# A change to a kernel

A Trainium2 kernel in Tile. Each change is traced through the code before it is run; then its result is given, and at the end why.

## The inputs

From the reference program:

~~~python
D_MODEL = 2048
BATCH = 1
SEQ = 256
DEPTH = 2
CHUNK = 64
EPS = 1e-6
HG_HEADS = 8
HG_DK = 128
HG_DV = 128
HG_WIDTH = HG_HEADS * HG_DV
HG_COLS = (HG_HEADS * HG_DK, HG_HEADS * HG_DK, HG_WIDTH, HG_WIDTH)
RW_HEADS = 16
RW_N = 64
RW_WIDTH = RW_HEADS * RW_N
RW_DECAY_LORA = 64
RW_AAA_LORA = 64
RW_GATE_LORA = 160
RW_GN_EPS = 64e-5
RW_COLS = (RW_WIDTH, RW_WIDTH, RW_WIDTH, RW_DECAY_LORA, RW_AAA_LORA, RW_GATE_LORA)
ML_HEADS = 4
ML_DQK = 128
ML_DV = 256
ML_GATE_CAP = 15.0
ML_COLS = (ML_HEADS * ML_DQK, ML_HEADS * ML_DQK, ML_HEADS * ML_DV, ML_HEADS, ML_HEADS, ML_HEADS * ML_DV)
MB_HEADS = 16
MB_HEADDIM = 64
MB_D_INNER = MB_HEADS * MB_HEADDIM
MB_D_STATE = 128
MB_GROUPS = 2
MB_CONV = 4
MB_XBC = MB_D_INNER + 2 * MB_GROUPS * MB_D_STATE
MB_COLS = (MB_D_INNER, MB_XBC, MB_HEADS)
E_IN_EVEN = sum(HG_COLS) + sum(RW_COLS)
E_IN_ODD = sum(ML_COLS) + sum(MB_COLS)
MIX_WIDTH_EVEN = HG_WIDTH + RW_WIDTH
MIX_WIDTH_ODD = ML_HEADS * ML_DV + MB_D_INNER
~~~

The reference program's inputs, by name, type and shape:

~~~text
x: float32 [1, 256, 2048]
norm_mix: float32 [2, 2048]
norm_ffn: float32 [2, 2048]
norm_final: float32 [2048]
w_in_even: float32 [1, 2048, 7456]
w_out_even: float32 [1, 2048, 2048]
hg_lb_table: float32 [2, 1024]
hg_norm: float32 [1, 1024]
rw_mu: float32 [1, 3360]
rw_w0: float32 [1, 1024]
rw_w2: float32 [1, 64, 1024]
rw_a0: float32 [1, 1024]
rw_a2: float32 [1, 64, 1024]
rw_g2: float32 [1, 160, 1024]
rw_k_k: float32 [1, 1024]
rw_k_a: float32 [1, 1024]
rw_r_k: float32 [1, 16, 64]
rw_ln_w: float32 [1, 1024]
rw_ln_b: float32 [1, 1024]
w_in_odd: float32 [1, 2048, 5656]
w_out_odd: float32 [1, 2048, 2048]
ml_i_bias: float32 [1, 4]
ml_f_bias: float32 [1, 4]
ml_norm: float32 [1, 1024]
mb_conv_w: float32 [1, 4, 1536]
mb_conv_b: float32 [1, 1536]
mb_dt_bias: float32 [1, 16]
mb_A_log: float32 [1, 16]
mb_D: float32 [1, 16]
mb_norm: float32 [1, 1024]
ffn_w_up: float32 [2, 2048, 11264]
ffn_w_down: float32 [2, 5632, 2048]
~~~

## The kernel

This version passes the check below. Parts that the changes do not touch are left out, as marked.

~~~python
import math
from contextlib import ExitStack
import numpy as np
import concourse.bacc as bacc
import concourse.bass as bass
import concourse.tile as tile
from concourse import bass_utils, mybir
from concourse.masks import make_identity
from concourse._compat import with_exitstack
F32 = mybir.dt.float32
F32R = mybir.dt.float32r
U32 = mybir.dt.uint32
# ... lines 13 to 15 left out
PSUM = bass.MemoryType.PSUM
P = 128
S = 256
D = 2048
KT = D // P
DFF = 5632
WK = 2
FWK = 2
# ... lines 24 to 30 stand in the diff
               b=10, B=11, bt=11, K=12, kt=12, Bg=13, X32=13, Y32=13.5, Kg=14, y=14)
QUAD_COL = dict(inv=0, gap=8, sm=16, var=24, z=32, tmp=96, sh=160, rhs0=544, rhs1=672, st1=800, st2=928, st3=1056,
# ... lines 33 to 38 stand in the diff
HG_F = 1024
HG_I = 2048
HG_G = 3072
RW0 = 4096
RW_L = RW0 + 3072
# ... lines 44 to 49 left out
class Arena:
    def __init__(self, *tiles):
        self.tiles, self.used = list(tiles), 0
        self.tile = self.tiles.pop(0)
    def take(self, shape):
        n = math.prod(shape[1:])
        if self.used + n > self.tile.shape[1]:
            self.tile, self.used = self.tiles.pop(0), 0
        v = self.tile[0:shape[0], self.used:self.used + n]
# ... lines 59 to 64 stand in the diff
        self.n = 0
        ep = lambda *x, **k: ctx.enter_context(tc.tile_pool(*x, **k))
        self.const = Arena(self.t(ep(name="const", bufs=1), [P, 1344], "const"))
        self.act_pool = ep(name="act", bufs=10)
        self.wp = ep(name="wts", bufs=2)
        self.small = self.stage = ep(name="small", bufs=2)
# ... lines 71 to 77 stand in the diff
        return pool.tile(shape, dt, tag=tag, name=f"{tag}_{self.n}", **kw)
    def bank(self):
        return self.t(self.pm, [P, 512], "m")
    def mul(self, out, a, b):
        self.nc.vector.tensor_tensor(out=out, in0=a, in1=b, op=ALU.mult)
# ... lines 83 to 86 left out
    def stt(self, out, a, s, b, op0, op1):
        self.nc.vector.scalar_tensor_tensor(out=out, in0=a, scalar=s, in1=b, op0=op0, op1=op1)
    def ts(self, out, a, s1, op0, s2=None, op1=None):
        if op1 is None:
            self.nc.vector.tensor_scalar(out=out, in0=a, scalar1=s1, scalar2=None, op0=op0)
        else:
            self.nc.vector.tensor_scalar(out=out, in0=a, scalar1=s1, scalar2=s2, op0=op0, op1=op1)
    def act(self, out, a, f, **k):
        self.nc.scalar.activation(out=out, in_=a, func=f, **k)
# ... lines 96 to 99 left out
    def mm(self, out, lhsT, rhs, start=True, stop=True):
        self.nc.tensor.matmul(out, lhsT, rhs, start=start, stop=stop)
# ... lines 102 to 123 left out
    def even_masks(self, c):
# ... lines 125 to 131 left out
        for tl, m, n in ((self.bd, 64, 64), (self.b8, 8, 8), (self.e8, 8, 1), (self.e32, 32, 1)):
# ... lines 133 to 135 left out
        for m in (1, 2, 4, 8, 16, 32, 64):
            tl = self.t(c, [P, P], f"lev{m}")
# ... lines 138 to 142 left out
    def even_masks_2(self, c):
        nc = self.nc
        up = self.t(c, [P, P], "up2")
        def fold(tag, x, n, o=None):
            o = self.t(c, [P, n], tag) if o is None else o
            nc.vector.tensor_reduce(out=o, in_=x.rearrange("p (j n) -> p n j", n=n), axis=AX.X, op=ALU.add)
            return o
        self.upsi = self.t(c, [P, 2, 64], "upsi")
        self.up4 = self.t(c, [P, 4, 64], "up4")
        self.mul(up, self.up, self.bd)
        fold("upi", up, 64, self.upsi[:, 1])
        self.sub(up, up, self.ident)
        fold("ups", up, 64, self.upsi[:, 0])
        self.mul(up, up, self.b8)
        fold("up8", up, 64, self.up4[:, 0])
        for i, m in enumerate((8, 16, 32)):
            fold("lev", self.lev[m], 64, self.up4[:, i + 1])
        self.id8 = fold("id8", self.ident, 8)
        self.m8, self.m32 = fold("m8", self.e8, 4), fold("m32", self.e32, 2)
    def same_block(self, v, size, keep, first=0):
        nb, n = v.shape[1:]
        pat = lambda x: [[x, nb], [0, n]]
        self.nc.gpsimd.affine_select(out=v, in_=v, compare_op=ALU.is_ge, fill=0.0, base=-first,
# ... lines 166 to 172 stand in the diff
        col = self.t(self.const, [P, P], "col" + tag)
# ... lines 174 to 180 stand in the diff
        ps = self.bank()
        self.tr(ps[:, 0:P], stage)
        nc.vector.tensor_copy(out=col, in_=ps[:, 0:P])
        cols = {n: col[:, o:o + rows] for (n, _, rows, _), o in zip(parts, off.values())}
        cols["all_" + tag] = col
        return cols
    def load_columns(self):
        a = self.a
        f = lambda ap: ap.rearrange("(r c) -> r c", c=P)
        self.c = {}
        self.c.update(self.columns("a", [
            ("norm_mix", a["norm_mix"].rearrange("l (r c) -> (l r) c", c=P), 32, P),
            ("norm_ffn", a["norm_ffn"].rearrange("l (r c) -> (l r) c", c=P), 32, P),
            ("hg_norm", f(a["hg_norm"][0]), 8, P),
            ("hg_lb", a["hg_lb_table"].rearrange("l (r c) -> (l r) c", c=P), 16, P),
# ... lines 196 to 202 stand in the diff
        self.c.update(self.columns("b", [
            ("mu", f(a["rw_mu"][0, 0:3328]), 26, P),
            ("mut", a["rw_mu"][0:1, 3328:3360], 1, 32),
            ("w0", f(a["rw_w0"][0]), 8, P),
            ("a0", f(a["rw_a0"][0]), 8, P),
            ("k_k", f(a["rw_k_k"][0]), 8, P),
            ("k_a", f(a["rw_k_a"][0]), 8, P),
# ... lines 210 to 220 stand in the diff
    def weight_tiles(self):
        return [self.t(self.wp, [P, WK, 512], tag, F32 if tag == "raw" else F32R, bufs=n) for tag, n in RING.items()]
    def weights(self, src):
        n, c = src.shape[1:]
        raw, hi, lo = (t[:, :, 0:n * c] for t in self.weight_tiles())
        for i in range(n):
            self.nc.sync.dma_start(raw[:, :, i * c:(i + 1) * c], src[:, i, :].rearrange("(k p) c -> p k c", p=P))
        self.split(hi, lo, raw)
        return hi, lo
    def weights_ahead(self, src, n, pool):
        raw = self.t(pool, [P, n * WK, 512], "raw", bufs=FRAW)
        self.nc.sync.dma_start(raw, src.rearrange("(k p) c -> p k c", p=P))
        for i in range(n):
# ... lines 234 to 244 stand in the diff
                if g % (FWK * WK) == 0:
                    parts = self.weights_ahead(w[r:r + FWK * WK * P, c0:c0 + 512], FWK, pool)
                hi, lo = next(parts)
            for j in range(WK):
                xh, xl = xt(ks[g + j])
                first, last = g + j == 0, g + j == nk - 1
                for t in range(2):
                    sl = slice(t * P, (t + 1) * P)
                    self.mm(ps[t], xh[:, sl], hi[:, j, :], start=first, stop=False)
                    self.mm(ps[t], xh[:, sl], lo[:, j, :], start=False, stop=False)
                    self.mm(ps[t], xl[:, sl], hi[:, j, :], start=False, stop=last)
                    yield
        return ps
    def bulk_b(self, xt, w):
        ncol = w.shape[1] * w.shape[2]
        nb = (ncol + P - 1) // P
        ps = [self.t(self.ps, [P, 2, S], "b") for _ in range((nb + 1) // 2)]
        for g in range(0, KT, WK):
            hi, lo = self.weights(w[g * P:(g + WK) * P])
            for j in range(WK):
                xh, xl = xt(g + j)
                first, last = g + j == 0, g + j == KT - 1
                for b in range(nb):
                    n = min(P, ncol - b * P)
                    o = ps[b // 2][0:n, b % 2, :]
                    cs = slice(b * P, b * P + n)
                    self.mm(o, hi[:, j, cs], xh, start=first and b % 2 == 0, stop=False)
                    self.mm(o, hi[:, j, cs], xl, start=False, stop=False)
                    self.mm(o, lo[:, j, cs], xh, start=False, stop=last and (b % 2 == 1 or b == nb - 1))
                    if b % 2 == 1 or b == nb - 1:
                        yield
        return ps
    def flow(self, bulk, lanes, ratio):
        self.queue = {k: [] for k in lanes}
        self.active = {k: [] for k in lanes}
        self.left = {}
        rest = {}
        credit = 0.0
        while bulk is not None or self.busy():
            for k, n in lanes.items():
                q, act = self.queue[k], self.active[k]
                while q and len(act) < n:
                    act.append(q.pop(0))
                for g in list(act):
                    if rest.get(id(g)):
                        rest[id(g)] -= 1
                        continue
                    got = next(g, self)
                    if got is self:
                        act.remove(g)
                        rest.pop(id(g), None)
                    elif got:
                        rest[id(g)] = got
            credit += ratio
            while bulk is not None and (credit >= 1.0 or not self.busy()):
                credit = max(credit - 1.0, 0.0)
                if next(bulk, self) is self:
                    bulk = None
    def busy(self):
        return any(self.queue.values()) or any(self.active.values())
    def put(self, kind, group, task):
        self.left[group] = self.left.get(group, 0) + 1
        def counted():
            yield from task
            self.left[group] -= 1
        self.queue[kind].append(counted())
    def wait(self, *groups):
        while any(self.left.get(g) for g in groups):
            yield
    def run_all(self, g):
        while True:
            try:
                next(g)
            except StopIteration as e:
                return e.value
    def slot(self, dt=F32):
        return self.t(self.act_pool, [P, 8, S], "act", dt)
    def halves(self):
        return self.slot(F32R), self.slot(F32R)
    def at(self, halves):
        return lambda k: tuple(x[:, k % 8, :] for x in halves[k // 8])
# ... lines 326 to 330 left out
    def norm_stats(self, tag):
        nc = self.nc
        ss = self.t(self.small, [P, 2, 4], "ss")
        for cb in range(4):
            for t in range(2):
                junk = self.t(self.stage, [P, 512], "xs")
                self.act(junk, self.h[t][:, cb * 512:(cb + 1) * 512], AF.Square, accum_out=ss[:, t, cb:cb + 1])
        r = self.t(self.small, [P, 2], "rs")
# ... lines 339 to 356 stand in the diff
                gb = g[:, cb * 4:cb * 4 + 4].unsqueeze(2).broadcast_to([P, 4, P])
                self.mul(xs, ps.rearrange("p (j t) -> p j t", t=P), gb)
# ... lines 359 to 365 stand in the diff
            dg = self.t(self.small, [P, P], "diag")
            self.ts(dg, self.ident, rstd[:, t:t + 1], ALU.mult)
            self.mm(ps[:, t * P:(t + 1) * P], self.ones, dg)
        bc = self.t(self.small, [P, S], "rstdbc", bufs=1)
        self.nc.scalar.copy(out=bc, in_=ps[:, 0:S])
        return bc
# ... lines 372 to 378 stand in the diff
            both = self.slot(F32R)
            hi, lo = both[:, 0:4], both[:, 4:8]
# ... lines 381 to 387 stand in the diff
    def ffn(self, l):
        up, dn = self.a["ffn_w_up"][l], self.a["ffn_w_down"][l]
        xt, rstd = self.normed_t(self.c["norm_ffn"][:, l * 16:(l + 1) * 16])
        with self.tc.tile_pool(name=f"ffn{l}", bufs=2) as fp:
            for blocks in ((0, 1, 2, 3), (4, 5, 6, 7), (8, 9, 10)):
                halves = [self.halves() for _ in range((len(blocks) + 1) // 2)]
                for i, b in enumerate(blocks):
                    pg = self.run_all(self.bulk_a(xt, up, b * 512, list(range(KT)), pool=fp))
                    sg = self.t(fp, [P, 2, 512], "sg")
                    for t in range(2):
                        self.act(sg[:, t, :], pg[t], AF.Silu, scale=rstd[:, t:t + 1])
                    pu = self.run_all(self.bulk_a(xt, up, DFF + b * 512, list(range(KT)), pool=fp))
                    for t in range(2):
# ... lines 401 to 407 left out
                        sl = (slice(None), slice(o, o + 4), slice(t * P, (t + 1) * P))
                        self.split(*(v[sl] for v in halves[i // 2]), pv)
                gt = self.at(halves)
                ks = list(range(4 * len(blocks)))
                for cb in range(4):
                    ps = self.run_all(self.bulk_a(gt, dn, cb * 512, ks, rows0=blocks[0] * 512, pool=fp))
                    for t in range(2):
                        hs = self.h[t][:, cb * 512:(cb + 1) * 512]
                        self.add(hs, hs, ps[t])
    def lerp(self, out, ps, r, n=P):
# ... lines 418 to 446 stand in the diff
            q, j = divmod(p, 2)
            if j == 0:
                yield from self.wait(f"rw{q - AHEAD}")
# ... lines 450 to 503 stand in the diff
            self.nc.tensor.matmul(out[s], lhsT[s], rhs[s], start=start, stop=stop)
    def T(self, tag, shape=(P, S), bufs=2):
        return self.t(self.mx, list(shape), tag, bufs=bufs)
    def quad_tile(self, tag, shape):
        at = int(QUAD_AT[tag] * 512) if tag in QUAD_AT else QUAD + QUAD_COL[tag]
        v = self.lane[0:shape[0], at:at + math.prod(shape[1:])]
        names = "abcd"[:len(shape) - 1]
        return v.rearrange(f"p ({' '.join(names)}) -> p {' '.join(names)}", **dict(zip(names, shape[1:])))
    def rwkv_quad(self, q, r, k, v):
        nc, c = self.nc, self.c
        CM, W = (P, 8, 64), (P, 2 * S)
        T = lambda tag, shape=W: self.quad_tile(tag, shape)
        ps2 = slice(q * 2, q * 2 + 2)
        flat = lambda x: x.rearrange("p c n -> p (c n)")
        sg, aa, gate = (flat(x[:, ps2, :]) for x in (self.sg, self.aa, self.gate))
        V8 = lambda x: x.rearrange("p (c t) -> p c t", t=64)
        pairs = lambda x: x.rearrange("p (j c) t -> p j c t", j=2)
        halves = lambda x: ((q * 2 + j, x[:, j * S:(j + 1) * S]) for j in range(2))
        col = lambda n, p: c[n][:, p:p + 1]
        C4, C8 = range(4), range(8)
        by = lambda x, n: x.unsqueeze(1).broadcast_to([P, n] + list(x.shape[1:]))
        bank8 = lambda: self.bank().rearrange("p (c t) -> p c t", t=64)
        rows = [slice(h * 64, (h + 1) * 64) for h in range(2)]
        def heads(out, lhsT, rhs, cs=C8):
            for ch in cs:
                self.both(out[:, ch, :], lhsT[:, ch, :], rhs[:, ch, :])
        def turned(x, cs=C8):
            ps = bank8()
            for ch in cs:
                for s in rows:
                    self.mm(ps[s, ch, :], x[s, ch, :], self.ident[s, s])
# ... lines 535 to 541 stand in the diff
        self.stt(k2, k2, 1.0, k, ALU.add, ALU.mult)
        for p, x in halves(bon):
            js = slice((p - q * 2) * S, (p - q * 2 + 1) * S)
            self.stt(x, r[:, js], col("r_k", p), k2[:, js], ALU.mult, ALU.mult)
        yield 1
        ps = self.bank()
        for t in C4:
            self.mm(ps[:, t * 2:t * 2 + 2], sq[:, t * P:(t + 1) * P], self.bd[:, 0:P:64])
        inv = T("inv", (P, 8))
        self.ts(inv, ps[:, 0:8], 1e-24, ALU.max)
# ... lines 552 to 559 left out
        self.act(V8(E), R8, AF.Exp, scale=KAPPA)
# ... lines 561 to 566 left out
        self.act(AR, AR, AF.Exp, scale=-KAPPA)
        self.act(gap, gap, AF.Exp, scale=-KAPPA)
        ps = self.bank()
# ... lines 570 to 577 left out
        ps = self.bank()
# ... lines 579 to 584 left out
        nc.scalar.copy(out=vt, in_=turned(V8(v)))
# ... lines 586 to 599 left out
        for j in range(2):
            js = slice(j * 4, j * 4 + 4)
# ... lines 602 to 606 left out
        for j in range(2):
            js = slice(j * 4, j * 4 + 4)
# ... lines 609 to 623 left out
        for n in range(1, 7):
            w = 7 - n
            self.mul(tmp[:, :, 0:w], sh[:, n - 1, :, n + 1:8], z[:, :, n:n + 1].broadcast_to([P, 8, w]))
# ... lines 627 to 630 left out
        for n, o in (("Bg", bt), ("Kg", kt)):
            nc.scalar.copy(out=part(o), in_=part(turned(turns[n], C3)))
        yield
        X, Y, Y64 = T("X32", (P, 8, 32)), T("Y32", (P, 8, 32)), T("Y", (P, 8, 2, 32))
# ... lines 635 to 642 stand in the diff
        for i, m in enumerate((8, 16, 32)):
            yield
            ps = self.bank()[:, 0:S].rearrange("p (c n) -> p c n", n=32)
            heads(ps, M4[:, i + 1], X)
            y = T("y", (P, 8, 32))
            nc.scalar.copy(out=y, in_=ps)
            yield
            ps = self.bank()[:, 0:S].rearrange("p (c n) -> p c n", n=32)
# ... lines 651 to 661 left out
        def chunk(x, ch):
            return pairs(x)[:, :, ch, :]
        def summed(ch, *terms):
            ps = self.bank()[:, 0:P].rearrange("p (j t) -> p j t", j=2)
            for i, (lhsT, rhs) in enumerate(terms):
                for j in range(2):
                    self.both(ps[:, j, :], lhsT[:, j * 4 + ch, :], rhs(j), start=i == 0 and j == 0,
                              stop=i == len(terms) - 1 and j == 1)
            return ps
        own = lambda x, ch: lambda j: x[:, j * 4 + ch, :]
        state = lambda ch: lambda j: st[ch][:, j, :]
# ... lines 673 to 684 stand in the diff
                st[ch + 1] = T(f"st{ch + 1}", (P, 2, 64))
                if ch:
                    sd = T("sd", (P, 2, 64))
                    self.mul(sd, st[ch], gap[:, :, ch:ch + 1].broadcast_to([P, 2, 64]))
                    self.add(st[ch + 1], sd, pst)
# ... lines 690 to 692 left out
        po = bank8()
        for i in C8:
            j, ch = divmod(i, 4)
# ... lines 696 to 702 left out
        self.sub(o, po, sm.unsqueeze(2).broadcast_to(list(CM)))
# ... lines 704 to 708 left out
        yield 1
        self.mul(o, o, var.unsqueeze(2).broadcast_to(list(CM)))
        yield 1
        oc = T("oc")
# ... lines 713 to 719 stand in the diff
        nc, c, mx, T = self.nc, self.c, self.mx, self.T
        lt = c["hg_lb"]
        mxx, e0, e1, lb, oml = (self.t(self.wk, [P, 8], f"lb{i}") for i in range(5))
        nc.vector.tensor_tensor(out=mxx, in0=lt[:, 0:8], in1=lt[:, 8:16], op=ALU.max)
        self.sub(e0, lt[:, 0:8], mxx)
        self.sub(e1, lt[:, 8:16], mxx)
        self.act(e0, e0, AF.Exp)
        self.act(e1, e1, AF.Exp)
        self.add(e1, e0, e1)
# ... lines 729 to 739 stand in the diff
        vs = self.slot().rearrange("p (i t h) s -> p i t (h s)", i=2, t=2)
        self.vv, sg = vs[:, 0], vs[:, 1]
# ... lines 742 to 760 stand in the diff
        k = f
        L, en = (self.T("he", (P, 2, S), 3) for _ in range(2))
        self.act(L, f, AF.Abs)
        self.act(L, L, AF.Exp, scale=-1.0)
# ... lines 765 to 778 stand in the diff
        T = lambda tag, shape=W, bufs=1: self.T(tag, shape, bufs)
        flat = lambda x: x.rearrange("p h s -> p (h s)")
# ... lines 781 to 793 stand in the diff
            mid = V(b)[:, :, m - 1:m].broadcast_to([P, 2 * S // (2 * m), m])
            self.sub(V(e)[:, :, 0:m], mid, V(b)[:, :, 0:m])
            self.sub(V(e)[:, :, m:2 * m], V(b)[:, :, m:2 * m], mid)
            self.act(e, e, AF.Exp)
# ... lines 798 to 803 left out
        ps = self.bank()[:, 0:16].rearrange("p (a n) -> p a n", n=4)
# ... lines 805 to 808 left out
        for m in (1, 2, 4, 8, 16, 32, 64):
            nh = P // (2 * m)
            ps = self.bank()[:, 0:S].rearrange("p (a j r) -> p a j r", a=4, r=m)
            ef = flat(e)
            for a in range(4):
                half = ef.rearrange("p (j r) -> p j r", r=2 * m)[:, a * nh:(a + 1) * nh, m:2 * m]
                self.mm(ps[:, a], ef[:, a * P:(a + 1) * P], half)
            mask = self.lev[m].bitcast(U32).rearrange("p (j r) -> p j r", r=2 * m)[:, :, m:2 * m]
            nc.vector.copy_predicated(out=own.rearrange("p a (j r) -> p a j r", r=2 * m)[:, :, :, m:2 * m],
# ... lines 818 to 823 stand in the diff
                self.sub(e[:, :, lo], b[:, :, P - 1:P].broadcast_to([P, 2, P]), b[:, :, lo])
                self.act(e[:, :, hi], b[:, :, hi], AF.Exp)
                self.act(e[:, :, lo], e[:, :, lo], AF.Exp)
                self.mul(e[:, :, hi], e[:, :, hi], q[:, :, hi])
                self.mul(e[:, :, lo], e[:, :, lo], k[:, :, lo])
            yield
        ps = self.bank()[:, 0:S].rearrange("p (h t) -> p h t", t=P)
        for h in range(2):
            self.mm(ps[:, h, :], e[:, h, 0:P], e[:, h, P:S])
        cross = T("hcr", (P, 2, P))
        nc.scalar.copy(out=cross, in_=ps)
        yield
        po = self.bank().rearrange("p (h t s) -> p h t s", h=2, t=2)
# ... lines 837 to 842 left out
        sq, on = (T("he", (P, 2, 2, P), 3) for _ in range(2))
# ... lines 844 to 851 left out
        ps = self.bank().rearrange("p (h t s) -> p h t s", h=2, t=2)
# ... lines 853 to 856 left out
    def gate_consts(self):
        nc, a, c = self.nc, self.a, self.const
        self.gb = self.t(c, [80, 1], "gb")
        nc.gpsimd.memset(self.gb, 0.0)
        self.alog = self.t(c, [80, 1], "alog")
        nc.gpsimd.memset(self.alog, 0.0)
        col = lambda x: x.rearrange("o c -> c o")
        nc.sync.dma_start(self.gb[0:4], col(a["ml_i_bias"]))
        nc.sync.dma_start(self.gb[32:36], col(a["ml_f_bias"]))
        nc.sync.dma_start(self.gb[64:80], col(a["mb_dt_bias"]))
        nc.sync.dma_start(self.alog[64:80], col(a["mb_A_log"]))
        self.dcol = self.t(c, [P, 16], "dcol")
        nc.sync.dma_start(self.dcol, a["mb_D"].broadcast_to([P, 16]))
# ... lines 870 to 872 left out
        raw, hi, lo = (t.rearrange("p k c -> p (k c)")[:, 0:640].rearrange("p (k c) -> p k c", c=80)
                       for t in self.weight_tiles())
# ... lines 875 to 880 left out
    def gates(self, xt, bc, wk, rowp, cols):
        nc = self.nc
        ps = self.t(self.ps, [P, 2, S], "b")
# ... lines 884 to 893 left out
        T = lambda tag, rows=80: self.t(wk, [rows, S], tag)
# ... lines 895 to 908 left out
        self.act(e, e, AF.Exp, scale=-1.0)
# ... lines 910 to 927 left out
        lf, m, F = T("lf", 4), T("m", 4), T("F", 4)
# ... lines 929 to 945 left out
        ar = rowp[64:80]
# ... lines 947 to 952 left out
        ps = self.bank()
# ... lines 954 to 956 left out
        self.rows = [self.t(self.mx, [P, S], f"row{i}", F32R, bufs=1) for i in range(2)]
        self.split(*self.rows, rowp)
        self.pick = self.t(self.mx, [P, P], "pick", F32R, bufs=1)
        nc.scalar.copy(out=self.pick, in_=self.ident)
        self.cols = cols
    def odd_layer(self):
        c = self.c
        w = self.a["w_in_odd"][0]
        xt, rstd = self.normed_t(c["norm_mix"][:, 16:32])
        bc = self.rstd_rows(rstd)
        with self.tc.tile_pool(name="mix1", bufs=2) as mx:
            self.mx = mx
            wk = self.wk = Arena(self.t(mx, [P, 3608], "kept", bufs=1))
# ... lines 970 to 972 left out
    def odd_bulk(self, xt, w, rstd, bc, rowp, cols):
        nc, c, mx = self.nc, self.c, self.mx
        wide = lambda x: x.rearrange("p (t a) s -> p t (a s)", t=2)
        sz = wide(self.slot())
        scratch = Arena(*(self.slot().rearrange("p k s -> p (k s)") for _ in range(3)))
        xbc = self.t(self.wk, [P, 4, S], "xbc")
        def gate(cb):
# ... lines 980 to 985 left out
        x, ml = wide(self.slot()), wide(self.slot())
        qk = self.slot()
        for g in (2, 0, 1):
            ps = yield from self.bulk_b(xt, w[:, MB_X + g * 512:MB_X + (g + 1) * 512].unsqueeze(1))
            xs = xbc if g == 2 else self.t(mx, [P, 4, S], "xs")
            for b in range(2):
                cv = self.t(mx, [P, 2, S], "cv")
                self.scaled(cv, ps[b], bc)
                for j in range(2):
# ... lines 995 to 998 left out
                    for n in range(1, 4):
                        self.stt(y[:, n:S], cv[:, j, 0:S - n], wc(3 - n), y[:, n:S], ALU.mult, ALU.add)
                    self.act(xs[:, b * 2 + j, :], y, AF.Silu, bias=c["conv_b"][:, i:i + 1])
            if g < 2:
                for t in range(2):
                    ps = self.bank()
                    for j in range(4):
                        self.tr(ps[:, j * P:(j + 1) * P], xs[:, j, t * P:(t + 1) * P])
                    nc.scalar.copy(out=x[:, t, g * 512:(g + 1) * 512], in_=ps)
                self.put("m", "mb", self.mamba(x, xbc, sz, g))
        yield from self.mlstm(xt, w, rstd, bc, ml, qk)
# ... lines 1010 to 1019 stand in the diff
        ps = self.bank()
        self.mm(ps[:, 0:S], bm[:, 0:P], cm)
        self.mm(ps[:, S:S + P], bm[:, P:S], cm[:, P:S])
        cb = self.t(mx, [P, 3, P], "cb")
        self.mul(cb[:, 0, :], ps[:, 0:P], self.up)
        nc.scalar.copy(out=cb[:, 1, :], in_=ps[:, P:S])
        self.mul(cb[:, 2, :], ps[:, S:S + P], self.up)
        yield
        py = [self.bank().rearrange("p (h c) -> p h c", c=64) for _ in range(2)]
        for i in range(8):
# ... lines 1030 to 1034 left out
            hs = slice(h * 64, (h + 1) * 64)
# ... lines 1036 to 1055 left out
        for j in range(4):
# ... lines 1057 to 1060 left out
            self.act(sz[:, :, k * P:(k + 1) * P], ps.rearrange("p (t s) -> p t s", s=P), AF.Identity,
                     scale=c["mb_norm"][:, k:k + 1])
    def pair_decays(self, row):
        ps = self.bank()[:, 0:S]
# ... lines 1065 to 1067 left out
        col = lambda t: self.cols[:, t, row:row + 1]
# ... lines 1069 to 1073 left out
        nc, c, mx, cols = self.nc, self.c, self.mx, self.cols
        q, k = qk[:, 0:4, :], qk[:, 4:8, :]
        for o, c0 in ((q, 0), (k, 512)):
# ... lines 1077 to 1085 left out
        for cb in range(2):
# ... lines 1087 to 1097 left out
    def mlstm_head(self, h, q, k, v, og, em):
        nc, c, mx, cols = self.nc, self.c, self.mx, self.cols
# ... lines 1100 to 1102 left out
        ps = self.bank()
# ... lines 1104 to 1107 left out
        po = [self.bank()[:, 0:257] for _ in range(2)]
# ... lines 1109 to 1125 left out
        on = self.t(mx, [P, 2, 256], "mlon")
        for t in range(2):
            self.stt(on[:, t, :], po[t][:, 0:256], ss[:, t:t + 1], og[:, t, h * 256:(h + 1) * 256],
                     ALU.mult, ALU.mult)
        yield
        for j in range(2):
            ps = self.bank()[:, 0:S]
            for t in range(2):
                self.tr(ps[:, t * P:(t + 1) * P], on[:, t, j * P:(j + 1) * P])
            kb = h * 2 + j
            self.act(og[:, :, kb * P:(kb + 1) * P], ps.rearrange("p (t s) -> p t s", s=P), AF.Identity,
                     scale=c["ml_norm"][:, kb:kb + 1])
# ... lines 1138 to 1145 stand in the diff
        self.ffn(0)
        self.odd_layer()
        with self.tc.tile_pool(name="fin", bufs=1) as fp:
            gb = self.t(fp, [P, D], "gb")
            self.nc.sync.dma_start(gb, self.a["norm_final"].unsqueeze(0).broadcast_to([P, D]))
            self.ffn(1)
            self.final(gb)
    def final(self, gb):
        nc = self.nc
        rstd = self.norm_stats("f")
        ov = self.out.rearrange("(t p) d -> p t d", p=P)
        cs = [slice(i * 512, (i + 1) * 512) for i in range(4)]
# ... lines 1158 to 1184 left out
~~~

## The check

Each version is built for the chip and then run in the instruction-level simulator with its race detector on. The run must end, and the outputs must be finite and agree with the reference within bounds. A version can fail by a data race, a semaphore race, a deadlock, NaN or inf, wrong values, a read of memory that it has not written, or a refusal by the build. The simulator fills memory that was never written with NaN and refuses most reads of bytes that still belong to an earlier tile. Tile gives a tile its slot at its first write; tiles of one tag take their slots in the order in which the code first writes them, while other ready work may be reordered; a deadlock over slots is found when the kernel is built.

## Change 1, to the kernel above

~~~diff
--- before.py
+++ after.py
@@ -24,7 +24,7 @@
 FRAW = 3
 RING = dict(raw=3, whi=3, wlo=3)
 AHEAD = 2
-ORDER = 'hpphhpphpphpph'
+ORDER = 'hlpphpphhpphpph'
 EVEN_RATIO = 3.0
 ODD_RATIO = 3.0
 QUAD_AT = dict(bon=0, AR=1, kka=3, mrb=3, vt=4, E=5, mak=5, o=5, invw=6, sq=6, kk=7, M4=7, Y=7, oc=7, sqk=8, u=8, k2=9,
@@ -33,6 +33,7 @@
                 sd=1184)
 QUAD = 15 * 512
 LANE = QUAD + 1312
+LORA = 3 * 1024 + 6 * 256
 EPS = 1e-6
 RW_GN_EPS = 64e-5
 KAPPA = math.exp(-0.5)
@@ -59,6 +60,14 @@
         self.used += n
         names = "abcd"[:len(shape) - 1]
         return v.rearrange(f"p ({' '.join(names)}) -> p {' '.join(names)}", **dict(zip(names, shape[1:])))
+class Ring:
+    def __init__(self, tile, n, size):
+        self.views = [tile[:, i * size:(i + 1) * size] for i in range(n)]
+    def take(self, shape):
+        v = self.views.pop(0)
+        self.views.append(v)
+        names = "abcd"[:len(shape) - 1]
+        return v.rearrange(f"p ({' '.join(names)}) -> p {' '.join(names)}", **dict(zip(names, shape[1:])))
 class Trunk:
     def __init__(self, ctx, tc, a, out):
         self.ctx, self.tc, self.nc, self.a, self.out = ctx, tc, tc.nc, a, out
@@ -71,7 +80,7 @@
         self.ps = ep(name="psb", bufs=4, space=PSUM)
         self.pm = ep(name="psm", bufs=4, space=PSUM)
     def t(self, pool, shape, tag, dt=F32, bufs=None):
-        if isinstance(pool, Arena):
+        if isinstance(pool, (Arena, Ring)):
             return pool.take(shape)
         self.n += 1
         kw = {} if bufs is None else {"bufs": bufs}
@@ -166,7 +175,7 @@
                                      pattern=pat(-size), channel_multiplier=1)
         self.nc.gpsimd.affine_select(out=v, in_=v, compare_op=ALU.is_ge, fill=0.0, base=first + keep - 1,
                                      pattern=pat(size), channel_multiplier=-1)
-    def columns(self, tag, parts):
+    def columns(self, tag, parts, queue):
         nc = self.nc
         stage = self.t(self.small, [P, P], "diag")
         nc.gpsimd.memset(stage, 0.0)
@@ -174,7 +183,7 @@
         r = 0
         off = {}
         for name, ap, rows, width in parts:
-            nc.sync.dma_start(stage[r:r + rows, 0:width], ap)
+            queue.dma_start(stage[r:r + rows, 0:width], ap)
             off[name] = r
             r += rows
         assert r <= P
@@ -196,7 +205,7 @@
             ("ml_norm", f(a["ml_norm"][0]), 8, P),
             ("mb_norm", f(a["mb_norm"][0]), 8, P),
             ("conv_b", f(a["mb_conv_b"][0]), 12, P),
-        ]))
+        ], self.nc.scalar))
     def load_more_columns(self):
         a = self.a
         f = lambda ap: ap.rearrange("(r c) -> r c", c=P)
@@ -210,11 +219,11 @@
             ("r_k", a["rw_r_k"][0].rearrange("(r h) c -> r (h c)", h=2), 8, P),
             ("ln_w", f(a["rw_ln_w"][0]), 8, P),
             ("ln_b", f(a["rw_ln_b"][0]), 8, P),
-        ]))
+        ], self.nc.sync))
         self.c["mu"] = self.c["all_b"][:, 0:27]
         self.c.update(self.columns("c", [
             ("conv_w", a["mb_conv_w"][0].rearrange("j (r c) -> (j r) c", c=P), 48, P),
-        ]))
+        ], self.nc.sync))
     def split(self, hi, lo, src):
         self.nc.scalar.copy(out=hi, in_=src)
         self.sub(lo, src, hi)
@@ -234,11 +243,11 @@
             hi, lo = (self.t(self.wp, [P, WK, 512], tag, F32R, bufs=RING[tag]) for tag in ("whi", "wlo"))
             self.split(hi, lo, raw[:, i * WK:(i + 1) * WK, :])
             yield hi, lo
-    def bulk_a(self, xt, w, c0, ks, rows0=0, pool=None):
+    def bulk_a(self, xt, w, c0, ks, rows0=0, pool=None, rows=None):
         ps = [self.t(self.ps, [P, 512], "b") for _ in range(2)]
         nk = len(ks)
         for g in range(0, nk, WK):
-            r = rows0 + g * P
+            r = rows0 + g * P if rows is None else rows[g]
             if pool is None:
                 hi, lo = self.weights(w[r:r + WK * P, c0:c0 + 512].unsqueeze(1))
             else:
@@ -339,18 +348,13 @@
         nc.vector.tensor_reduce(out=r, in_=ss, axis=AX.X, op=ALU.add)
         self.rsqrt(r, 1.0 / D, EPS)
         return r
-    def normed_t(self, g, scaled=False):
+    def normed_t(self, g):
         halves = [self.halves() for _ in range(2)]
-        rstd = self.norm_stats("n") if scaled else None
         for cb in range(4):
             xh, xl = halves[cb // 2]
             for t in range(2):
                 ps = self.bank()
                 src = self.h[t][:, cb * 512:(cb + 1) * 512]
-                if scaled:
-                    hs = self.t(self.stage, [P, 512], "xs")
-                    self.act(hs, src, AF.Identity, scale=rstd[:, t:t + 1])
-                    src = hs
                 for j in range(4):
                     self.tr(ps[:, j * P:(j + 1) * P], src[:, j * P:(j + 1) * P])
                 xs = self.t(self.stage, [P, 4, P], "xs")
@@ -359,7 +363,7 @@
                 o = cb % 2 * 4
                 sl = (slice(None), slice(o, o + 4), slice(t * P, (t + 1) * P))
                 self.split(xh[sl], xl[sl], xs)
-        return self.at(halves), rstd if scaled else self.norm_stats("n")
+        return self.at(halves), self.norm_stats("n")
     def rstd_rows(self, rstd):
         ps = self.bank()
         for t in range(2):
@@ -372,7 +376,8 @@
     def scaled(self, out, ps, bc):
         nb = out.shape[1]
         self.mul(out, ps[:, 0:nb, :], bc.unsqueeze(1).broadcast_to([P, nb, S]))
-    def out_proj(self, w, mix, rows0, n=8):
+    def out_proj(self, w, mix, rows):
+        n = len(rows)
         if n == 8:
             hi, lo = self.halves()
         else:
@@ -381,7 +386,7 @@
         for k in range(0, n, 2):
             self.split(*(x[:, k:k + 2, :].rearrange("p k (t s) -> p k t s", s=P) for x in (hi, lo)), mix(k))
         for cb in range(4):
-            ps = yield from self.bulk_a(lambda k: (hi[:, k, :], lo[:, k, :]), w, cb * 512, list(range(n)), rows0=rows0)
+            ps = yield from self.bulk_a(lambda k: (hi[:, k, :], lo[:, k, :]), w, cb * 512, list(range(n)), rows=rows)
             for t in range(2):
                 hs = self.h[t][:, cb * 512:(cb + 1) * 512]
                 self.add(hs, hs, ps[t])
@@ -418,29 +423,29 @@
         self.act(out, ps, AF.Identity, scale=self.omu[0:n, r:r + 1])
         self.stt(out[:, 1:S], ps[:, 0:S - 1], self.c["mu"][0:n, r:r + 1], out[:, 1:S], ALU.mult, ALU.add)
     def even_layer(self):
-        nc, a, c = self.nc, self.a, self.c
-        w = a["w_in_even"][0]
+        c = self.c
+        w = self.a["w_in_even"][0]
         with ExitStack() as es:
             pool = lambda name, n: es.enter_context(self.tc.tile_pool(name=name, bufs=n))
             masks = pool("masks", 1)
-            with self.tc.tile_pool(name="start", bufs=6) as self.stage:
-                xt, _ = self.normed_t(c["norm_mix"][:, 0:16], scaled=True)
+            mx = self.mx = pool("mix0", 1)
+            self.lane = self.t(mx, [P, LANE], "lane")
+            self.wk = Arena(self.t(mx, [P, 600], "masks2"))
+            self.stage = Ring(self.lane[:, LORA:], 6, 512)
+            xt, self.rstd = self.normed_t(c["norm_mix"][:, 0:16])
             self.stage = self.small
-            self.load_more_columns()
-            self.gate_consts()
+            self.bc = self.rstd_rows(self.rstd)
             self.masks()
             self.even_masks(Arena(self.t(masks, [P, 1684], "masks")))
-            self.omu = self.t(self.const, [P, 27], "omu")
-            self.ts(self.omu, c["mu"], -1.0, ALU.mult, 1.0, ALU.add)
-            self.sg, self.aa, self.gate = (self.slot() for _ in range(3))
-            with self.tc.tile_pool(name="lora", bufs=1) as lp:
-                self.lora(xt, w, *(self.slot().rearrange("p k s -> p (k s)") for _ in range(2)),
-                          self.t(lp, [P, 3, S], "lora"))
-            mx = self.mx = pool("mix0", 1)
-            wk = self.wk = Arena(self.t(mx, [P, 600], "masks2"))
-            self.even_masks_2(wk)
-            self.lane = self.t(mx, [P, LANE], "lane")
-            self.flow(self.even_bulk(xt, w), dict(rw=1, hg=1), EVEN_RATIO)
+            self.flow(self.even_bulk(xt, w), dict(rw=1, hg=1, lo=1), EVEN_RATIO)
+    def even_consts(self):
+        self.load_more_columns()
+        self.gate_consts()
+        self.even_masks_2(self.wk)
+        self.omu = self.t(self.const, [P, 27], "omu")
+        self.ts(self.omu, self.c["mu"], -1.0, ALU.mult, 1.0, ALU.add)
+        self.half_rstd = self.t(self.small, [P, 2], "halfrs", bufs=1)
+        self.ts(self.half_rstd, self.rstd, 0.5, ALU.mult)
     def even_bulk(self, xt, w):
         wr = w[:, RW0:RW_L].rearrange("d (i c) -> d i c", i=3)
         def pair(p):
@@ -450,54 +455,71 @@
                 self.rkv = self.T("rkv", (P, 3, 2, S), AHEAD)
             rkv = self.rkv
             ps = yield from self.bulk_b(xt, wr[:, :, p * P:(p + 1) * P])
+            u = self.T("rkvs", (P, 3, S), 1)
+            for i in range(2):
+                self.scaled(u[:, i * 2:min(i * 2 + 2, 3), :], ps[i], self.bc)
             for i in range(3):
-                self.lerp(rkv[:, i, j, :], ps[i // 2][:, i % 2, :], i * 8 + p)
+                self.lerp(rkv[:, i, j, :], u[:, i, :], i * 8 + p)
             if j == 1:
+                yield from self.wait("lo")
                 self.put("rw", f"rw{q}", self.rwkv_quad(q, *(rkv[:, i].rearrange("p j s -> p (j s)") for i in range(3))))
         hg = self.hgrn(xt, w)
         pairs = iter(range(8))
         for x in ORDER:
             if x == "p":
                 yield from pair(next(pairs))
+            elif x == "l":
+                yield from self.lora(xt, w)
             else:
                 yield from next(hg)
         self.load_x()
         wo = self.a["w_out_even"][0]
         half = lambda v: v.rearrange("p t (j s) -> p j t s", s=P)
-        def rw(i):
-            yield from self.wait(f"rw{i * 2}", f"rw{i * 2 + 1}")
-            yield from self.out_proj(wo, lambda k: self.gate[:, i * 4 + k:i * 4 + k + 2, :].rearrange(
-                "p k (t s) -> p k t s", s=P), 1024 + i * 512, 4)
-        yield from rw(0)
-        for i in range(2):
-            yield from self.wait(f"hg{i * 2}", f"hg{i * 2 + 1}")
-            yield from self.out_proj(wo, lambda k: half(self.hgo[i])[:, k:k + 2], i * 512, 4)
-        yield from rw(1)
-    def lora(self, xt, w, s0, s1, s2):
+        hgo = lambda k: half(self.hgo[k // 4])[:, k % 4:k % 4 + 2]
+        rwo = lambda k: self.gate[:, k:k + 2, :].rearrange("p k (t s) -> p k t s", s=P)
+        yield from self.wait("rw0", "rw1", "hg0", "hg1")
+        yield from self.out_proj(wo, lambda k: rwo(k) if k < 4 else hgo(k - 4),
+                                 [1024 + k * P for k in range(4)] + [k * P for k in range(4)])
+        yield from self.wait("hg2", "hg3")
+        yield from self.out_proj(wo, lambda k: hgo(k + 4), [512 + k * P for k in range(4)])
+        yield from self.wait("rw2", "rw3")
+        yield from self.out_proj(wo, lambda k: rwo(k + 4), [1536 + k * P for k in range(4)])
+    def lora(self, xt, w):
         nc, a, c = self.nc, self.a, self.c
-        wa, g2 = s0[:, 0:1024], s0[:, 1024:2048]
-        g2t, tl, gl, gt = s1[0:32, 0:1024], s2[:, 0, :], s2[:, 1, :], s2[0:32, 2, :]
+        self.sg, self.aa, self.gate = (self.slot() for _ in range(3))
+        ar = Arena(self.lane)
+        wa, g2, g2t = (self.t(ar, [P, 1024], x) for x in ("wa", "g2", "g2t"))
+        tl, gl, gt = (self.t(ar, [P, S], x) for x in ("tl", "gl", "gt"))
+        u = self.t(ar, [P, 2, S], "u"), self.t(ar, [P, 1, S], "u2")
+        assert ar.used == LORA
+        g2t, gt = g2t[0:32], gt[0:32]
         nc.sync.dma_start(wa[0:64], a["rw_w2"][0])
         nc.sync.dma_start(wa[64:128], a["rw_a2"][0])
         nc.sync.dma_start(g2, a["rw_g2"][0, 0:128])
         nc.sync.dma_start(g2t, a["rw_g2"][0, 128:160])
-        ps = self.run_all(self.bulk_b(xt, w[:, RW_L:RW_L + 288].unsqueeze(1)))
-        self.lerp(tl, ps[0][:, 0, :], 24)
+        ps = yield from self.bulk_b(xt, w[:, RW_L:RW_L + 288].unsqueeze(1))
+        self.scaled(u[0], ps[0], self.bc)
+        self.mul(u[1][0:32, 0, :], ps[1][0:32, 0, :], self.bc[0:32])
+        self.lerp(tl, u[0][:, 0, :], 24)
         self.act(tl[0:64], tl[0:64], AF.Tanh)
-        self.lerp(gl, ps[0][:, 1, :], 25)
+        self.lerp(gl, u[0][:, 1, :], 25)
         self.act(gl, gl, AF.Sigmoid)
-        self.lerp(gt, ps[1][0:32, 0, :], 26, n=32)
+        self.lerp(gt, u[1][0:32, 0, :], 26, n=32)
         self.act(gt, gt, AF.Sigmoid)
-        for p in range(8):
-            pw, pa, pg = (self.bank()[:, 0:S] for _ in range(3))
-            cs = slice(p * P, (p + 1) * P)
-            self.mm(pw, wa[0:64, cs], tl[0:64])
-            self.mm(pa, wa[64:128, cs], tl[64:128])
-            self.act(self.sg[:, p, :], pw, AF.Sigmoid, bias=c["w0"][:, p:p + 1])
-            self.act(self.aa[:, p, :], pa, AF.Sigmoid, bias=c["a0"][:, p:p + 1])
-            self.mm(pg, g2[:, cs], gl, stop=False)
-            self.mm(pg, g2t[:, cs], gt, start=False)
-            nc.scalar.copy(out=self.gate[:, p, :], in_=pg)
+        def gates():
+            for p in range(8):
+                yield
+                pwa = self.bank().rearrange("p (i s) -> p i s", i=2)
+                pg = self.bank()[:, 0:S]
+                cs = slice(p * P, (p + 1) * P)
+                self.mm(pwa[:, 0, :], wa[0:64, cs], tl[0:64])
+                self.mm(pwa[:, 1, :], wa[64:128, cs], tl[64:128])
+                self.mm(pg, g2[:, cs], gl, stop=False)
+                self.mm(pg, g2t[:, cs], gt, start=False)
+                self.act(self.sg[:, p, :], pwa[:, 0, :], AF.Sigmoid, bias=c["w0"][:, p:p + 1])
+                self.act(self.aa[:, p, :], pwa[:, 1, :], AF.Sigmoid, bias=c["a0"][:, p:p + 1])
+                nc.scalar.copy(out=self.gate[:, p, :], in_=pg)
+        self.put("lo", "lo", gates())
     def both(self, out, lhsT, rhs, start=True, stop=True):
         for h in range(2):
             s = slice(h * 64, (h + 1) * 64)
@@ -535,7 +557,7 @@
             return ps
         kk, sq, k2, bon = T("kk"), T("sqk"), T("k2"), T("bon")
         for p, x in halves(kk):
-            self.ts(x, k[:, (p - q * 2) * S:(p - q * 2 + 1) * S], col("k_k", p), ALU.mult)
+            self.act(x, k[:, (p - q * 2) * S:(p - q * 2 + 1) * S], AF.Copy, scale=col("k_k", p))
         self.act(sq, kk, AF.Square)
         for p, x in halves(k2):
             self.ts(x, self.aa[:, p, :], -1.0, ALU.add, col("k_a", p), ALU.mult)
@@ -635,8 +657,8 @@
         self.mul(Y.rearrange("p c (j n) -> p c j n", n=8), z.unsqueeze(2).broadcast_to([P, 8, 4, 8]),
                  self.m8.unsqueeze(1).unsqueeze(3).broadcast_to([P, 8, 4, 8]))
         def widened():
-            self.mul(Y64, Y.unsqueeze(2).broadcast_to([P, 8, 2, 32]),
-                     self.m32.unsqueeze(1).unsqueeze(3).broadcast_to([P, 8, 2, 32]))
+            for j in range(2):
+                self.act(Y64[:, :, j, :], Y, AF.Copy, scale=self.m32[:, j:j + 1])
         nc.vector.transpose(out=flat(X), in_=flat(Y))
         widened()
         Yf = Y64.rearrange("p c j n -> p c (j n)")
@@ -673,12 +695,12 @@
         for ch in C4:
             pr = summed(ch, (mak, own(vt, ch)), *([(A8, state(ch))] if ch else []))
             rhs = T(f"rhs{ch % 2}", (P, 2, 64))
-            nc.vector.tensor_copy(out=rhs, in_=pr)
+            nc.scalar.copy(out=rhs, in_=pr)
             yield
             pu = self.bank()[:, 0:P].rearrange("p (j t) -> p j t", j=2)
             for j in range(2):
                 self.both(pu[:, j, :], Yf[:, j * 4 + ch, :], rhs[:, j, :])
-            nc.vector.tensor_copy(out=chunk(u, ch), in_=pu)
+            nc.scalar.copy(out=chunk(u, ch), in_=pu)
             if ch < 3:
                 yield
                 pst = summed(ch, (kt, own(vt, ch)), (bt, own(u, ch)))
@@ -713,7 +735,7 @@
         po = flat(turned(o))
         for p, x in halves(oc):
             js = slice((p - q * 2) * S, (p - q * 2 + 1) * S)
-            self.ts(x, po[:, js], col("ln_w", p), ALU.mult, col("ln_b", p), ALU.add)
+            self.act(x, po[:, js], AF.Identity, scale=col("ln_w", p), bias=col("ln_b", p))
         self.add(oc, oc, bon)
         self.mul(gate, oc, gate)
     def hgrn(self, xt, w):
@@ -729,11 +751,12 @@
         nc.vector.reciprocal(out=e1, in_=e1)
         self.mul(e0, e0, e1)
         self.sub(lb, e0, e0)
-        self.ts(oml, lb, -1.0, ALU.mult, 1.0, ALU.add)
+        self.ts(oml, lb, -0.5, ALU.mult, 0.5, ALU.add)
         self.hgo = []
-        self.hkeys = self.slot()
         for half in range(2):
             yield self.hgrn_values(xt, w, half)
+            if not half:
+                self.hkeys = self.slot()
             for g in (half * 2, half * 2 + 1):
                 yield self.hgrn_keys(xt, w, g, lb, oml)
     def hgrn_values(self, xt, w, half):
@@ -742,19 +765,22 @@
         self.hgo.append(sg)
         ps = yield from self.bulk_a(xt, w, HG_I + half * 512, list(range(KT)))
         for t in range(2):
-            self.nc.scalar.copy(out=self.vv[:, t, :], in_=ps[t])
+            self.act(self.vv[:, t, :], ps[t], AF.Identity, scale=self.rstd[:, t:t + 1])
+        if not half:
+            self.even_consts()
         ps = yield from self.bulk_a(xt, w, HG_G + half * 512, list(range(KT)))
         for t in range(2):
-            self.act(sg[:, t, :], ps[t], AF.Tanh, scale=0.5)
+            self.act(sg[:, t, :], ps[t], AF.Tanh, scale=self.half_rstd[:, t:t + 1])
             self.ts(sg[:, t, :], sg[:, t, :], 0.5, ALU.mult, 0.5, ALU.add)
     def hgrn_keys(self, xt, w, g, lb, oml):
         T = self.T
         yield from self.wait(f"hg{g - 2}")
         ps = yield from self.bulk_b(xt, w[:, 0:2048].rearrange("d (i c) -> d i c", i=2)[:, :, g * S:(g + 1) * S])
         q, f = (self.hkeys[:, i:i + 2, :] for i in (g % 2 * 4, g % 2 * 4 + 2))
-        self.act(q, ps[0], AF.Tanh, scale=0.5)
-        self.stt(q, q, 1.0, ps[0], ALU.add, ALU.mult)
-        self.nc.scalar.copy(out=f, in_=ps[1])
+        self.scaled(q, ps[0], self.bc)
+        self.act(f, q, AF.Tanh, scale=0.5)
+        self.stt(q, f, 1.0, q, ALU.add, ALU.mult)
+        self.scaled(f, ps[1], self.bc)
         sl = slice(g % 2 * S, (g % 2 + 1) * S)
         self.put("hg", f"hg{g}", self.hgrn_heads(g * 2, q, f, self.vv[:, :, sl], self.hgo[g // 2][:, :, sl], lb, oml))
     def hgrn_gates(self, f, lf, lb, oml, hd):
@@ -765,14 +791,16 @@
         self.ts(en, f, -80.0, ALU.max)
         self.act(en, en, AF.Exp, scale=-1.0)
         self.act(L, L, AF.Ln, bias=1.0)
+        yield
         for j in range(2):
             self.act(en[:, j, :], en[:, j, :], AF.Ln, scale=lb[:, hd + j:hd + j + 1], bias=1.0)
         self.stt(lf, f, 0.0, L, ALU.min, ALU.subtract)
         self.stt(k, f, 0.0, L, ALU.max, ALU.add)
+        yield
         self.act(k, k, AF.Exp, scale=-1.0)
         self.add(lf, lf, en)
         for j in range(2):
-            self.ts(k[:, j, :], k[:, j, :], oml[:, hd + j:hd + j + 1], ALU.mult, 0.5, ALU.mult)
+            self.act(k[:, j, :], k[:, j, :], AF.Copy, scale=oml[:, hd + j:hd + j + 1])
     def hgrn_heads(self, hd, q, k, vv, sg, lb, oml):
         nc, c = self.nc, self.c
         W = (P, 2, S)
@@ -781,13 +809,14 @@
         quarters = lambda x: x.rearrange("p (a t) -> p a t", t=P)
         heads = lambda x: x.rearrange("p t (h s) -> p h t s", s=P)
         lf = T("hlf")
-        self.hgrn_gates(k, lf, lb, oml, hd)
+        yield from self.hgrn_gates(k, lf, lb, oml, hd)
         yield
         b = T("hb")
         nc.vector.tensor_tensor_scan(out=flat(b), data0=self.rst2.rearrange("p c t -> p (c t)"), data1=flat(lf),
                                      initial=0.0, op0=ALU.mult, op1=ALU.add)
         qk = T("he", bufs=3)
         self.mul(qk, q, k)
+        yield
         def decayed(m):
             V = lambda x: flat(x).rearrange("p (j r) -> p j r", r=2 * m)
             e = T("he", bufs=3)
@@ -818,6 +847,8 @@
                                       mask=mask.unsqueeze(1).broadcast_to([P, 4, nh, m]), data=ps)
             if m < 64:
                 e = decayed(2 * m)
+                if m in (4, 16):
+                    yield
             else:
                 e = T("he", bufs=3)
                 lo, hi = slice(0, P), slice(P, S)
@@ -1010,10 +1041,10 @@
         wo = self.a["w_out_odd"][0]
         blocks = lambda mix: lambda k: mix.rearrange("p t (j s) -> p j t s", s=P)[:, k:k + 2]
         yield from self.wait("mb")
-        yield from self.out_proj(wo, blocks(sz), 1024)
+        yield from self.out_proj(wo, blocks(sz), [1024 + k * P for k in range(8)])
         for i in range(2):
             yield from self.wait(f"ml{i}")
-            yield from self.out_proj(wo, blocks(ml[:, :, i * 512:(i + 1) * 512]), i * 512, 4)
+            yield from self.out_proj(wo, blocks(ml[:, :, i * 512:(i + 1) * 512]), [i * 512 + k * P for k in range(4)])
     def mamba(self, x, xbc, sz, g):
         nc, c, mx, cols = self.nc, self.c, self.mx, self.cols
         bm, cm = xbc[:, g, :], xbc[:, 2 + g, :]
@@ -1138,8 +1169,8 @@
     def start(self):
         nc, a = self.nc, self.a
         self.constants()
+        self.load_columns()
         self.load_x()
-        self.load_columns()
     def run(self):
         self.start()
         self.even_layer()
~~~

### Trace

1. The diff, hunk by hunk.
- `ORDER` gains an `l` (15 letters); new `LORA = 3*1024 + 6*256 = 4608`; new class `Ring`, accepted by `t`.
- `columns` takes a `queue`: set "a" on `nc.scalar`, sets "b" and "c" on `nc.sync`.
- `bulk_a` and `out_proj` take a list `rows`.
- `normed_t` loses pre-scaling; rstd is applied after the projections through `bc`, `rstd`, `half_rstd`.
- `even_layer`: `mix0` now opens before `normed_t`; `stage` is a `Ring` of 6 × 512 in `lane[:, LORA:]`; constants move to `even_consts`; new lane `lo`.
- `pair`: new tile `rkvs` (P,3,S), wait on "lo" before each quad.
- Output projection regrouped as 8 + 4 + 4 blocks.
- `lora`: a generator, buffers in `lane[:, 0:4608]`; `pw` and `pa` merge into one PSUM tile `pwa` (tag "m").
- `rwkv_quad`, `hgrn_gates`: VectorE ops moved to ScalarE; `oml` absorbs 0.5; `hkeys` taken later; extra yields.
- `start`: `load_columns` before `load_x`.

2. Counts. `'hlpphpphhpphpph'` reads h, l, pp, h, pp, hh, pp, h, pp, h: six h, eight p, one l. `hgrn` yields 2 × (1 values + 2 keys) = 6 generators and `pairs` holds 8. Both match.

3. Lane layout. `LANE = 7680 + 1312 = 8992`. The ring covers columns 4608 to 4608 + 3072 = 7680, in bounds. The arena takes 1024 × 3, then 256 × 3, then 512 and 256: 4608, so `assert ar.used == LORA` holds. Do lora buffers collide with quad tiles? `QUAD_AT` puts `bon` at column 0 and `sqk` at 4096, inside the lora range. `yield from self.wait("lo")` precedes every `put("rw", ...)`, so all eight gate trips are traced first, and `lane` is one tile whose accesses Tile tracks. The overlap is sequential.

4. First writes before moved reads. The first `h` is `hgrn_values(half=0)`, which calls `even_consts()` between its two `bulk_a` calls. That writes `half_rstd` before the `Tanh` that reads it, and `omu`, `mu`, `w0`, `a0` before `lora`'s `lerp` and `gates`. `self.rstd` and `self.bc` come from `even_layer`. `self.gate`, `sg`, `aa` are created in `l`, second in the order, before any quad. For the tail: ncol = 288, nb = 3, block 2 writes `ps[1][0:32, 0, :]`; `self.mul(u[1][0:32, 0, :], ps[1][0:32, 0, :], self.bc[0:32])` reads exactly those rows. In `pair`, ncol = 384: i = 0 reads `ps[0][:, 0:2]`, i = 1 has `u[:, 2:3]`, nb = 1, and reads `ps[1][:, 0:1]`, which block 2 wrote. No unwritten half is read.

5. The merged PSUM tile in `gates`. Before the change, `pw, pa, pg = (self.bank()[:, 0:S] for _ in range(3))` gave three live tiles, hence three banks. Now:
`pwa = self.bank().rearrange("p (i s) -> p i s", i=2)`
`self.mm(pwa[:, 0, :], wa[0:64, cs], tl[0:64])`
`self.mm(pwa[:, 1, :], wa[64:128, cs], tl[64:128])`
`bank()` is [128, 512] fp32, 2 KiB per partition, one bank. At p = 0, `cs` = 0:128. The first matmul reads operands from partitions 0–63, K = 64, M = 128, and writes columns 0–255 on partitions 0–127. The second reads from partitions 64–127 and writes columns 256–511 on partitions 0–127 of the same bank. Trips p = 3 and p = 7 differ only in `cs` (384:512, 896:1024).

Do the accumulation bits break? Each is `start=True, stop=True`; the second clears bits, not data, and nothing accumulates on columns 0–255 afterwards. Values survive that.

Are the two writes ordered? The Trainium skill, "TensorE: Matmul & The Clock Gate", states that the row position of a tile follows the operands' start partition, and that matmuls in different row groups run concurrently, starting a few nanoseconds apart. These two are row tiles 0 and 64, adjacent in the TensorE queue. They share no bytes of `pwa`, but that does not decide it: under Tile these two TensorE instructions get queue order only, so no semaphore stands between them. The Trainium skill, "PSUM — Partial Sum Buffer", states that different row tiles may not access one bank at once, that software has to synchronise them, and that two such writes into one bank × quadrant raise the collision error. Both cover all four quadrants, 256 columns each. This is an unordered PSUM bank conflict, present on all eight trips.

The helper `both` is a different case: `out[s]` follows `lhsT[s]`, so head 0 writes quadrants 0–1 and head 1 quadrants 2–3. In `pg`, `g2` and `g2t[0:32]` both start at partition 0 and accumulate on the same bytes, unchanged in form.

6. Slots of "act" (bufs 10). `xt` holds 4; `vs` of half 0 makes 5; `sg`, `aa`, `gate` make 8; `hkeys` 9; `vs` of half 1 makes 10. The first `out_proj` has n = 8 and takes `self.halves()`, two more. `xt`'s last reader is the final `h`, which ends before that call, so 4 slots release. `load_x` takes two slots before it, so the first call stands at 10 − 4 + 2 + 2 = 10; the second and third calls take one each, which fits once the first call's halves are released. "m" slots: `gates` now holds two banks per trip instead of three, each read within the same step, beside at most one hgrn task since no quad runs yet. No slot cycle appears in the printed lines.

7. Arithmetic. Token scale commutes with the projection: `bulk_a` outputs have tokens on partitions and take `rstd[:, t:t + 1]`; `bulk_b` outputs have tokens on the free axis and take `bc`. Scaling comes before the `lerp` shift, as needed. `tanh(0.5·rstd·x)` uses `half_rstd`. In `hgrn_keys`, `f` temporarily holds the tanh, is consumed by `stt`, then overwritten from `ps[1]`. `oml = −0.5·lb + 0.5` equals the former `(1 − lb)·0.5`. In `out_proj`, g = 0, 2 read `rows` 1024, 1280 with `rwo(0)`, `rwo(2)`; g = 4, 6 read 0, 256 with `hgo(0)`, `hgo(2)`; each WK pair is contiguous. `hgo(k + 4)` selects `hgo[1]` with rows 512 up, `rwo(k + 4)` rows 1536 up. The values line up.

8. Operand legality. ScalarE may issue DMAs and read PSUM, so the `queue` change and the `rhs`, `u`, `oc` moves stand. `AF.Copy` with a per-partition `scale` (three places) is a new form; the activation formula takes a [128,1] scale, and whether the builder restricts Copy the Trainium skill does not say. The SBUF total cannot be formed: `rkvs` adds 3 KiB and `halfrs` little, while the `lora` and `start` pools go, and the tags of the omitted lines are unknown.

9. Weighing. The row-tile conflict on `pwa` follows from printed lines, exists on every schedule, and is reached early, in the `lo` lane before any quad. A build refusal over `AF.Copy` or space would come earlier but is only possible and unsupported by printed lines. Counts, first writes, slots and values close. The forecast is a PSUM bank conflict reported as a data race.

Verdict before the run: it fails with a data race (chance of passing: 14 in 100).

### Result

The version failed with a data race.

~~~text
PsumBankConflict: PSUM bank conflict (core 0): PE WRITE(m_120_835) and the earlier PE WRITE(m_120_835) both use PSUM bank 4, partitions 0-31, and nothing orders them: the earlier instruction is PE instruction #402 and engine PE is only synchronized with PE instructions through #390. PSUM collision: two Tensor Engine matmuls from different row tiles (stationary operands at SBUF partitions 0 and 64, tiling mode 64x128) write the same PSUM bank quadrant (partitions 0-127 and 0-127) without ordering. The PE array runs different row tiles of one tiling mode concurrently; on trn2 this is NRT error 1004 (PSUM_COLLISION) at 4 or more fp32 columns per matmul and silently wrong sums at 1-2 columns.
Prior Instruction I-837 :  PE Matmult wait:S[Activation_49]>=55 out=[dt.float32@m_120_835_set:[[512, 128], [1, 256]]] in=[dt.float32@lane_6_104_set+3072:[[8992, 64], [1, 256]], dt.float32@lane_6_104_set:[[8992, 64], [1, 128]]] start_tensor_calc=True stop_tensor_calc=True tile_size=(64, 128) tile_position=(0, 0) 
Current Instruction I-838 :  PE Matmult out=[dt.float32@m_120_835_set+256:[[512, 128], [1, 256]]] in=[dt.float32@lane_6_104_set+578560:[[8992, 64], [1, 256]], dt.float32@lane_6_104_set+575488:[[8992, 64], [1, 128]]] start_tensor_calc=True stop_tensor_calc=True tile_size=(64, 128) tile_position=(64, 0)  update:S[PE_49]+=12
~~~

## Trying a fix

Step 5 found this fault. The tile `m_120_835` is `pwa`; instructions I-837 and I-838 are its two `self.mm` calls, tile positions (0, 0) and (64, 0). A repair has to give each row tile its own bank, as the separate `pw` and `pa` once had. No other printed line repeats the slip.

~~~diff
--- before.py
+++ after.py
@@ -510,13 +510,12 @@
             for p in range(8):
                 yield
-                pwa = self.bank().rearrange("p (i s) -> p i s", i=2)
-                pg = self.bank()[:, 0:S]
+                pw, pa, pg = (self.bank()[:, 0:S] for _ in range(3))
                 cs = slice(p * P, (p + 1) * P)
-                self.mm(pwa[:, 0, :], wa[0:64, cs], tl[0:64])
-                self.mm(pwa[:, 1, :], wa[64:128, cs], tl[64:128])
+                self.mm(pw, wa[0:64, cs], tl[0:64])
+                self.act(self.sg[:, p, :], pw, AF.Sigmoid, bias=c["w0"][:, p:p + 1])
+                self.mm(pa, wa[64:128, cs], tl[64:128])
+                self.act(self.aa[:, p, :], pa, AF.Sigmoid, bias=c["a0"][:, p:p + 1])
                 self.mm(pg, g2[:, cs], gl, stop=False)
                 self.mm(pg, g2t[:, cs], gt, start=False)
-                self.act(self.sg[:, p, :], pwa[:, 0, :], AF.Sigmoid, bias=c["w0"][:, p:p + 1])
-                self.act(self.aa[:, p, :], pwa[:, 1, :], AF.Sigmoid, bias=c["a0"][:, p:p + 1])
                 nc.scalar.copy(out=self.gate[:, p, :], in_=pg)
         self.put("lo", "lo", gates())
~~~

Two live tiles never share a bank, so row tiles 0 and 64 write different banks. A reused bank waits for its ScalarE reader. Each trip takes three of the rotating four "m" slots instead of two, but every tile is read before the next one is written, so one free slot is enough for progress. The failing version was already built, which weighs against a refusal over `AF.Copy` or space. A later fault hidden by this early stop remains the main risk. Chance of passing: 85 in 100.

The patched version passed the check.

The pass confirms that separate banks remove the conflict and that three "m" tiles per trip cause no slot deadlock; the patched version was not run on a chip. The patch cures the fault. It gives up the packing into `pwa`, back to three tiles, as before the change. Separate banks are not the only possible repair, as the try says: the rule also allows one bank if the second write is made to wait until the first has completed. Moving the two `self.act` lines between the matmuls was not tested alone, so its need is not proven.

## Why change 1 failed

The rule comes from the message and from the Trainium skill, "PSUM — Partial Sum Buffer": different row tiles of one tiling mode may not write one bank × quadrant without synchronisation, and disjoint columns give no protection. Before the change `pw, pa, pg` were three live tiles in three banks. With 256 fp32 columns per matmul, above the threshold of 4, both sources give error 1004 on trn2 when the writes overlap (chip not run).

The trace in hindsight. Step 5 decided it, from the operand partitions and the missing order between the two adjacent matmuls.

The doubts of step 8 are settled: the version was built and simulated, so neither `AF.Copy` with a per-partition `scale` nor SBUF space was refused. No second fault showed. Step 6 rested on left-out lines of `hgrn_heads` and `rwkv_quad`, and step 3 on the left-out uses of quad tiles. The patched version keeps the lane layout, the "act" slots and the arithmetic of steps 3, 4, 6 and 7, and its pass supports them in the simulator only; the "m" count of step 6 rises from two banks per trip to three.

To carry over. When a change packs two matmul outputs into one PSUM tile, compare the start partitions of their operands and the quadrants of their outputs: different row tiles of one tiling mode writing the same bank × quadrant need separate banks, or a wait or an explicit drain that keeps the second write behind the end of the first, even with disjoint columns. Queue order alone is not such a wait.
